# A change to a kernel

A Trainium2 kernel in Tile. Each change is traced through the code before it is run; then its result is given, and at the end why.

## The inputs

From the reference program:

~~~python
D_MODEL = 2048
BATCH = 1
SEQ = 256
DEPTH = 1
N_DIFF_HEADS = 8
DIFF_QK_DIM = 64
DIFF_V_DIM = 2 * DIFF_QK_DIM
N_DSA_HEADS = 8
DSA_HEAD_DIM = 128
N_IDX_HEADS = 16
IDX_DIM = 64
INDEX_TOPK = 256
D_FF = ((8 * D_MODEL // 3 + 255) // 256) * 256
ROPE_THETA = 500000.0
ROPE_FRACTION = 4
Q_BLOCK = 128
ADA_CHUNKS = 6
RMS_EPS = 1e-6
DIFF_Q = N_DIFF_HEADS * 2 * DIFF_QK_DIM
DIFF_K = N_DIFF_HEADS * 2 * DIFF_QK_DIM
DIFF_V = N_DIFF_HEADS * DIFF_V_DIM
DSA_Q = N_DSA_HEADS * DSA_HEAD_DIM
DSA_K = DSA_HEAD_DIM
DSA_V = DSA_HEAD_DIM
IDX_Q = N_IDX_HEADS * IDX_DIM
IDX_K = IDX_DIM
IDX_W = N_IDX_HEADS
PROJ_SIZES = (DIFF_Q, DIFF_K, DIFF_V, DSA_Q, DSA_K, DSA_V, IDX_Q, IDX_K, IDX_W)
PROJ_TOTAL = sum(PROJ_SIZES)
MIX_WIDTH = DIFF_V + N_DSA_HEADS * DSA_HEAD_DIM
N_HEADS = 16
QK_NOPE_DIM = 128
ROPE_DIM = 64
V_HEAD_DIM = 128
Q_LORA_RANK = 512
KV_LORA_RANK = 512
MLA_WIDTH = N_HEADS * V_HEAD_DIM
CONV_WIDTH = D_MODEL
CONV_K = 3
ROPE_THETA_2 = 10000.0
BLOCK_Q = 128
def setup_inputs(seed=0):
    out = dict(first_inputs(seed))
    for name, value in second_inputs(seed + 1).items():
        if name != "x":
            out[name + "_2"] = value
    return out
def setup_inputs(seed=0):
    import zlib
    import numpy as np
    out = dict(_drawn_inputs(seed))
    spreads = {}
    factors = {'lambda_q1': 8.0, 'q_a_norm_g_2': 8.0, 'kv_a_norm_g_2': 8.0, 'post_norm_g_2': 4.022}
    for name, (base, spread) in spreads.items():
        noise = np.random.default_rng([zlib.crc32(name.encode()), seed]).standard_normal(out[name].shape)
        drawn = base * np.exp(spread * noise) if base else spread * noise
        out[name] = __import__('jax').numpy.asarray(drawn.astype(out[name].dtype))
    for name, factor in factors.items():
        out[name] = (out[name] * factor).astype(out[name].dtype)
    return out
~~~

## The kernel

This version passes the check below. Parts that the changes do not touch are left out, as marked.

~~~python
import math
from collections import deque
from contextlib import ExitStack
import concourse.bass as bass
import concourse.tile as tile
from concourse import mybir
from concourse._compat import with_exitstack
F32 = mybir.dt.float32
R32 = mybir.dt.float32r
BF = mybir.dt.bfloat16
I32 = mybir.dt.int32
AF = mybir.ActivationFunctionType
OP = mybir.AluOpType
AX = mybir.AxisListType
P = 128
D = 2048
EPS = 1e-6
NEG = -1.0e30
TWO_PI = 2.0 * math.pi
MAGIC = 12582912.0
CW1 = 6.28125
CW2 = 0.0019350051879882812
CW3 = 3.0199159819e-07
PI_LO = 3.1415925
N_RAW, N_SPLIT, LOOK = 4, 4, 3
WAIT = 4.84
POLL = 1.0
DLAT, NEAR = 1.0, 1
class Handle:
    def __init__(self):
        self.done = False
@with_exitstack
def kernel_body(ctx: ExitStack, tc: tile.TileContext, a, freq, out):
    nc = tc.nc
    ctx.enter_context(nc.allow_low_precision("operands split exactly into two parts"))
    cst = ctx.enter_context(tc.tile_pool(name="cst", bufs=1))
    bigp = ctx.enter_context(tc.tile_pool(name="big", bufs=1))
    rawp = ctx.enter_context(tc.tile_pool(name="raw", bufs=1))
    whp = ctx.enter_context(tc.tile_pool(name="wh", bufs=N_SPLIT))
    wlp = ctx.enter_context(tc.tile_pool(name="wl", bufs=N_SPLIT))
    wk = ctx.enter_context(tc.tile_pool(name="wk", bufs=4))
    smp = ctx.enter_context(tc.tile_pool(name="sm", bufs=20))
    psm = ctx.enter_context(tc.tile_pool(name="psm", bufs=3, space=bass.MemoryType.PSUM))
    psx = ctx.enter_context(tc.tile_pool(name="psx", bufs=1, space=bass.MemoryType.PSUM))
    drp = ctx.enter_context(tc.tile_pool(name="drp", bufs=1, space=bass.MemoryType.DRAM))
    ctx.enter_context(tc.manual_schedule())
    V, A, G = nc.vector, nc.scalar, nc.gpsimd
    clock = {"t": 0.0}
    class PE:
        @staticmethod
        def matmul(o, l, r, **kw):
            n = 1
            for d in r.shape[1:]:
                n *= d
            clock["t"] += n * (4.0 if r.dtype == F32 else 1.0) / 2400.0 * (0.25 if l.shape[1] == 32 else 1.0)
            return nc.tensor.matmul(o, l, r, **kw)
        @staticmethod
        def transpose(o, i, idn):
            clock["t"] += 0.109
            return nc.tensor.transpose(o, i, idn)
    T = PE
    slots = deque(range(14))
    slot_of = {}
    def big(name, shape=(P, 8, 256), dt=F32):
        if not slots:
            reclaim()
        i = slots.popleft()
        t = bigp.tile(list(shape), dt, name=name, tag=f"b{i}")
        slot_of[name] = i
        return t
    def free(*names):
        for n in names:
            slots.append(slot_of.pop(n))
    def wtile(shape=(P, 512), dt=F32, tag="w", bufs=4, name="w"):
        return wk.tile(list(shape), dt, name=name, tag=tag, bufs=bufs)
    def hold(name="hold"):
        return wtile(tag="hold", bufs=2, name=name)
    def small(n, name="sm"):
        t = smp.tile([P, 16], F32, name=name, tag="s")
        return t[:, :n]
    state = {"ada_free": False, "flip": 0, "sc_free": True, "mflip": 0}
    def mm_bank():
        if state["sc_free"]:
            state["mflip"] = (state["mflip"] + 1) % 5
            if state["mflip"] >= 3:
                return psx.tile([P, 512], F32, name="mm", tag="sc", bufs=2)
        return psm.tile([P, 512], F32, name="mm", tag="mm")
    def set_state(k, v):
        state[k] = v
    def tp_bank():
        if state["ada_free"]:
            state["flip"] = (state["flip"] + 1) % 3
            if state["flip"] == 0:
                return psx.tile([P, 512], F32, name="tpb", tag="ada")
        return psx.tile([P, 512], F32, name="tp", tag="tp", bufs=2)
    def sc_bank():
        return psx.tile([P, 512], F32, name="sc", tag="sc", bufs=2)
    bg = []
    H = {}
    def step_gen(e):
        try:
            d = next(e[0])
            e[1] = max(e[1], clock["t"] - 1.0) + (WAIT if d is None else d)
            return True
        except StopIteration:
            e[2].done = True
            return False
    def spawn(gen, name=None):
        h = Handle()
        if name is not None:
            H[name] = h
        e = [gen, clock["t"], h]
        if step_gen(e):
            bg.append(e)
        return h
    def tick(jump=False):
        if jump and bg:
            clock["t"] = max(clock["t"], min(e[1] for e in bg))
        for e in sorted(bg, key=lambda e: e[1]):
            while e[1] <= clock["t"]:
                if not step_gen(e):
                    bg.remove(e)
                    break
    def mark(name):
        H[name] = Handle()
        H[name].done = True
    def require(names, where):
        while not all(x in H and H[x].done for x in names):
            assert bg, (names, where)
            tick(True)
    def flush():
        while bg:
            tick(True)
    def done(*names):
        return all(x in H and H[x].done for x in names)
    class Grp:
        def __init__(self, name, w, c0, n, kcs, lhs, post, need=None, ts=(0, 1), begin=1, end=1):
            self.name, self.w, self.c0, self.n, self.kcs = name, w, c0, n, list(kcs)
            self.lhs, self.post, self.need = lhs, post, need
            self.ts, self.begin, self.end = ts, begin, end
            self.ps = {}
# ... lines 142 to 165 left out
    def reclaim():
        for r in ring:
            if r[0] == "big":
                ring.remove(r)
                slots.append(r[1])
                lent["now"] -= 1
                return True
        return False
    def lend(n):
        lent["max"] = n
        while lent["now"] > n and reclaim():
            pass
    def release(it):
        ring.append(it["res"])
        lend(lent["max"])
    def run(steps):
# ... lines 182 to 201 left out
        def pump_dma():
            while pos["dma"] < len(items):
# ... lines 204 to 211 left out
                if it["res"][0] == "raw":
                    it["tile"] = rawp.tile([P, 2048], F32, name="raw", tag=f"raw{it['res'][1]}")
                else:
                    it["tile"] = bigp.tile([P, 2048], F32, name="rawb", tag=f"b{it['res'][1]}")
# ... lines 216 to 228 left out
        def pump_split(cur):
            while pos["split"] < len(units):
# ... lines 231 to 241 left out
                wh = whp.tile([P, 2, 512], R32, name="wh", tag="wh")
                wl = wlp.tile([P, 2, 512], R32, name="wl", tag="wl")
# ... lines 244 to 297 left out
    def keep_warm(g, t):
        if t in g.ps:
            return
        g.ps[t] = mm_bank()
        for _ in range(12):
            nc.tensor.matmul(g.ps[t], negi, caus[:, None, :].to_broadcast([P, 4, P]), start=True, stop=True,
                             skip_group_check=True)
# ... lines 305 to 317 left out
    def call(fn):
        return {"kind": "call", "fn": fn}
    def pipe(items, stages, offs, every):
        ev = sorted((i * every + offs[j], -j, i) for i in range(len(items)) for j in range(len(stages)))
        t = 0.0
        for tt, j, i in ev:
            if tt > t:
                yield tt - t
                t = tt
            stages[-j](items[i])
    v1 = wtile(tag="P", bufs=4, name="v1")
# ... lines 329 to 344 left out
    ident = cst.tile([P, P], F32, name="ident")
    G.memset(ident, 0.0)
    G.affine_select(ident, ident, pattern=[[1, P]], base=0, channel_multiplier=-1,
                    compare_op=OP.not_equal, fill=1.0)
    negi = cst.tile([P, P], BF, name="negi")
    V.tensor_scalar(negi, ident, NEG, None, op0=OP.mult)
    caus = cst.tile([P, P], BF, name="caus")
    G.memset(caus, 1.0)
    G.affine_select(caus, caus, pattern=[[1, P]], base=0, channel_multiplier=-1,
                    compare_op=OP.is_gt, fill=0.0)
    mhalf = cst.tile([P, 16], F32, name="mhalf")
    G.memset(mhalf, -0.5)
    zk = cst.tile([P, 2, 256], F32, name="zk")
    G.memset(zk, 0.0)
    col1 = cst.tile([P, P], F32, name="col1")
# ... lines 360 to 362 left out
    csil = cst.tile([P, 16], F32, name="csil")
    A.activation(csil, col1[:, 0:16], AF.Silu)
    ones32 = cst.tile([P, 32], F32, name="ones32")
    G.memset(ones32, 1.0)
    def crep(kc):
        return csil[:, kc:kc + 1].to_broadcast([P, 32])
    def rope(x3, rot, t, dst=None):
        o, h, f = ROPE[rot]
        n = x3.shape[1]
        ta = wtile(name="ra")[:, :n * rot].rearrange("p (n r) -> p n r", r=rot)
        tb = wtile(name="rb")[:, :n * rot].rearrange("p (n r) -> p n r", r=rot)
        c = rcos[:, t, f:f + h][:, None, None, :].to_broadcast([P, n, 2, h])
        s1 = rsin[:, t, o:o + h][:, None, :].to_broadcast([P, n, h])
        s2 = rsin[:, t, o + h:o + rot][:, None, :].to_broadcast([P, n, h])
        V.tensor_mul(ta.rearrange("p n (s h) -> p n s h", s=2), x3.rearrange("p n (s h) -> p n s h", s=2), c)
        V.tensor_mul(tb[:, :, 0:h], x3[:, :, h:rot], s1)
        V.tensor_mul(tb[:, :, h:rot], x3[:, :, 0:h], s2)
        V.tensor_add(x3 if dst is None else dst, ta, tb)
    NF = 56
    ROPE = {16: (0, 8, 0), 32: (16, 16, 8), 64: (48, 32, 24)}
    col2 = cst.tile([P, 64], F32, name="col2")
    gdiff = cst.tile([P, 1], F32, name="gdiff")
    rcos = cst.tile([P, 2, NF], F32, name="rcos")
    rsin = cst.tile([P, 2, 112], F32, name="rsin")
    nlam = cst.tile([P, 1], F32, name="nlam")
    pos = cst.tile([P, 4], I32, name="pos")
    def tables():
        v2 = wtile(tag="P", bufs=4, name="v2")[:, :P]
# ... lines 391 to 449 left out
    def rstd_of(ssq, n, width, name="rstd"):
        k = ssq.shape[1]
        v = small(k, name + "v")
        V.tensor_scalar(v, ssq, 1.0 / width, EPS, op0=OP.mult, op1=OP.add)
        r = small(k, name)
        G.tensor_tensor(r, v, mhalf[:, :k], op=OP.pow)
        return r
    def sum4(s4, name="ssum"):
        r = small(1, name)
        V.tensor_reduce(r, s4, axis=AX.X, op=OP.add)
        return r
    def quad_transpose(src, pb=None):
        pb = pb if pb is not None else tp_bank()
        n = src.shape[1] // P
        for j in range(n):
            T.transpose(pb[:, j * P:(j + 1) * P], src[:, j * P:(j + 1) * P], ident)
        return pb[:, :n * P].rearrange("p (c q) -> p c q", q=P)
    def part(pair, kc):
        return pair[kc // 8], kc % 8
    def hilo_lhs(hi, lo):
        def f(kc, t):
            return (hi[kc // 8][:, kc % 8, t * P:(t + 1) * P], lo[kc // 8][:, kc % 8, t * P:(t + 1) * P])
        return f
    def mk_pair(name):
        return ([big(f"{name}h0", dt=R32), big(f"{name}h1", dt=R32)],
                [big(f"{name}l0", dt=R32), big(f"{name}l1", dt=R32)])
    def free_pair(name):
        free(f"{name}h0", f"{name}h1", f"{name}l0", f"{name}l1")
    def put_quad(pair, q, t, src, scale=None):
        hi, lo = pair
        k = 4 * q
        h = hi[k // 8][:, k % 8:k % 8 + 4, t * P:(t + 1) * P]
        l = lo[k // 8][:, k % 8:k % 8 + 4, t * P:(t + 1) * P]
        if scale is None:
            A.activation(h, src, AF.Copy)
            V.tensor_sub(l, src, h)
        else:
            A.activation(h, src, AF.Copy, scale=scale)
            V.scalar_tensor_tensor(l, src, scale, h, op0=OP.mult, op1=OP.subtract)
    FLIP = 8.0
    n_flip = [0]
    def flip_out(src, n=512, wait=2.0, scr=None):
        n_flip[0] += 1
        dr = drp.tile([P, 512], F32, name=f"flip{n_flip[0]}")
        if scr is None:
            scr = wtile(tag="PT", bufs=2, name="scr")
        v = scr[:, :n]
        V.transpose(v if len(src.shape) == 2 else v.rearrange("p (h d) -> p h d", h=src.shape[1]), src)
        yield wait
        for i in range(4):
            d = bass.AP(tensor=dr.tensor, offset=dr.offset + 32 * i, ap=[[P, 32], [32 * P, n // 32], [1, 32]])
            nc.sync.dma_start(d, scr[32 * i:32 * i + 32, :n].rearrange("p (b r) -> p b r", r=32))
        yield FLIP
        return dr
    def flip_in(dr, dst, b0=0, step=4, p0=0, n=P):
        s = bass.AP(tensor=dr.tensor, offset=dr.offset + b0 * 32 * P + p0 * P,
                    ap=[[P, n], [step * 32 * P, dst.shape[1]], [1, P]])
        nc.sync.dma_start(dst, s)
    def flip_quad(src, dst=None, scr=None):
        dr = yield from flip_out(src, 512, 2.0, scr)
        if dst is None:
            dst = wtile(tag="P", bufs=4, name="fm").rearrange("p (c q) -> p c q", q=P)
        flip_in(dr, dst)
        yield FLIP
        return dst
    def ada_item(load, use, after=lambda: None):
        return {"kind": "ada", "item": {"kind": "ada", "load": load, "use": use}, "after": after}
    w_ada = a["w_ada"][0]
    nT = []
    CH = [(0, 2), (2, 2), (4, 4), (8, 4), (12, 4)]
    hid = {}
    Acol = cst.tile([P, 16], F32, name="Acol")
    tcol = cst.tile([P, 16], F32, name="tcol")
    Afcol = cst.tile([P, 16], F32, name="Afcol")
    tfcol = cst.tile([P, 16], F32, name="tfcol")
    def ada_chunk(ci):
        k0, nk = CH[ci]
        w = nk * P
        per = 1024 // w
        st = {}
        def mk(i):
            def load(tl):
                v = tl.rearrange("p (s c n) -> p s c n", s=2, n=w)
                for s in range(2):
                    nc.sync.dma_start(v[:, s], w_ada[i * per * P:(i + 1) * per * P,
                                                     s * D + k0 * P:s * D + k0 * P + w]
                                      .rearrange("(c p) n -> p c n", p=P))
            def use(tl):
                if i == 0:
                    st["ps"] = psx.tile([P, 512], F32, name="ada", tag="ada")
                v = tl.rearrange("p (s c n) -> p s c n", s=2, n=w)
                for c in range(per):
                    kc = i * per + c
                    for s in range(2):
                        r = 32 * (s + 2 * (c % 2))
                        T.matmul(st["ps"][r:r + 32, :w], crep(kc), v[:, s, c, :],
                                 start=kc < 2, stop=kc >= 14, tile_position=(0, r),
                                 skip_group_check=True)
            def after():
                if (i + 1) * per == 16:
                    spawn(ada_chunk_fin(ci, st["ps"]), f"h{ci}")
            return ada_item(load, use, after)
        return [mk(i) for i in range(16 // per)]
    def ada_chunk_fin(ci, ps):
        k0, nk = CH[ci]
# ... lines 555 to 557 left out
        yield 3.0
        pb = quad_transpose(sb[:, :w])
        c2_ = small(16, "c2")
        c2 = c2_[:, :2 * nk].rearrange("p (k g) -> p k g", g=2)
# ... lines 562 to 586 left out
    def ada_full(which, fin, engs="P" * 16):
# ... lines 588 to 590 left out
        def mk(kc):
            def load(tl):
                nc.sync.dma_start(tl, w_ada[kc * P:(kc + 1) * P, which * D:(which + 1) * D])
            def rows(lhs, src, first, last):
                if first and firstp is None:
                    st["ps"] = tp_bank()
                elif first:
                    st["ps"] = psx.tile([P, 512], F32, name="ada", tag="ada")
                for j in range(4):
                    T.matmul(st["ps"][32 * j:32 * j + 32, :], lhs, src[:, 512 * j:512 * (j + 1)],
                             start=first, stop=last, tile_position=(0, 32 * j), skip_group_check=True)
            def use(tl):
                if engs[kc] == "P":
                    rows(crep(kc), tl, kc == firstp, kc == 15 and not away)
                elif kc == away[0]:
                    st["acc"] = big(f"adacc{which}", (P, D))
                    V.tensor_scalar(st["acc"], tl, csil[:, kc:kc + 1], None, op0=OP.mult)
                else:
                    V.scalar_tensor_tensor(
                        st["acc"], tl, csil[:, kc:kc + 1], st["acc"], op0=OP.mult, op1=OP.add)
            def finish():
                if away:
                    yield 7.0
                    rows(ones32, st["acc"], firstp is None, True)
                    free(f"adacc{which}")
                yield from fin(st["ps"])
            def after():
                if kc == 15:
                    spawn(finish(), f"ada{which}")
            return ada_item(load, use, after)
        return [mk(kc) for kc in range(16)]
    def col_fin(dst, boff, scale_g=None):
        def gen(ps):
            sb = wtile(name="adasb")
            A.activation(sb, ps, AF.Copy)
            yield 4.13
            pb = quad_transpose(sb)
            d = dst.rearrange("p (j b) -> p b j", b=4)
            V.tensor_copy(d, pb[:, :, 0:P:32])
            V.tensor_add(dst, dst, col1[:, boff:boff + 16])
            if scale_g is not None:
                V.scalar_tensor_tensor(dst, dst, 1.0, col1[:, scale_g:scale_g + 16], op0=OP.add,
                                       op1=OP.mult)
        return gen
    def row_fin(name, which, gname):
        def gen(ps):
# ... lines 637 to 654 left out
            line = drp.tile([4, 512], F32, name=f"line{name}")
# ... lines 656 to 663 left out
    ssx = cst.tile([P, 2, 4], F32, name="ssx")
# ... lines 665 to 671 left out
        A.activation(wtile(name="junk"), xs, AF.Square, accum_out=ssx[:, 0, q:q + 1])
    nT.extend([big("nT0"), big("nT1")])
    for t in range(2):
# ... lines 675 to 680 left out
        for q in range(4):
            xs = x_t[t][:, 512 * q:512 * (q + 1)]
            V.tensor_scalar(xs, xs, r, None, op0=OP.mult)
            pb = quad_transpose(xs)
            d = nT[q // 2][:, 4 * (q % 2):4 * (q % 2) + 4, t * P:(t + 1) * P]
            if q % 4 == 3:
                V.tensor_copy(d, pb)
            else:
                A.activation(d, pb, AF.Copy)
        for i in (2 * t, 2 * t + 1):
# ... lines 691 to 700 left out
    def acc_ap(c0, n, t):
        if c0 < D:
            return acc["A", (c0 % 1024) // 512][:, t, c0 // 1024, :]
        if c0 < 2 * D:
            return acc["VS"[c0 // 1024 - 2]][:, t, c0 % 1024:c0 % 1024 + n]
        return acc["C", t][:, c0 - 2 * D:c0 - 2 * D + n]
    w_in = a["w_in"][0]
    def post_acc(c0, n, first):
        def post(t, ps):
            d = acc_ap(c0, n, t)
            if first:
                A.activation(d, ps, AF.Copy)
            elif t == 0:
                V.tensor_add(d, ps, d)
            else:
                w = wtile(name="pa")
                A.activation(w[:, :n], ps, AF.Copy)
                G.tensor_add(d, w[:, :n], d)
            yield 0
        return post
    lhs1 = lambda kc, t: (hid["hi"][kc // 8][:, kc % 8, t * P:(t + 1) * P],
                          hid["lo"][kc // 8][:, kc % 8, t * P:(t + 1) * P])
    IDX_G = [(4352, 512), (4864, 296), (5160, 296)]
    S_G = [(4096, 256), (3072, 512), (3584, 512)]
    D_G = [(1024, 512), (0, 512), (2048, 512), (1536, 512), (512, 512), (2560, 512)]
    def win_groups(cols, kcs, first, tag):
        s = []
        for c0, n in cols:
            g = Grp(f"win{c0}_{tag}", w_in, c0, n, kcs, lhs1, post_acc(c0, n, first),
                    need=lambda ks, t: [f"h.{k // 2 * 2}" for k in ks])
            s += g.steps()
        return s
    iws = cst.tile([P, 2, 16], F32, name="iws")
    def idx_gen():
        iqT = big("iqT")
        for t in range(2):
            rope(acc["C", t][:, 256:1344].rearrange("p (n d) -> p n d", d=64)[:, :, 0:16], 16, t)
# ... lines 738 to 743 left out
            T.transpose(pb[:, :P], ikd[:, :P], ident)
            A.activation(zk[0:64, 0, t * P:(t + 1) * P], pb[0:64, :P], AF.Copy)
            A.activation(zk[64:128, 1, t * P:(t + 1) * P], pb[64:128, :P], AF.Copy)
            yield 2.0
            for q in range(2):
                pb = quad_transpose(acc["C", t][:, 256 + 512 * q:768 + 512 * q])
                A.activation(iqT[:, 4 * q:4 * q + 4, t * P:(t + 1) * P], pb, AF.Copy)
                yield 2.0
        I = [acc["C", t][:, 1360:1616] for t in range(2)]
        live = {}
        def s0(it):
            t, p = it
            nk = P * (t + 1)
            b = sc_bank()
            live[it] = b
            T.matmul(b[:, :2 * nk].rearrange("p (j k) -> p j k", j=2), iqT[:, p, t * P:(t + 1) * P],
                     zk[:, :, :nk], start=True, stop=True)
        def s1(it):
            t, p = it
            nk = P * (t + 1)
            r = wtile(tag="P", bufs=4, name="rel")
            A.activation(r[:, :2 * nk], live[it][:, :2 * nk], AF.Relu)
            live[it] = r
        def s2(it):
            t, p = it
            nk = P * (t + 1)
            r = live.pop(it)
            d = I[t][:, :nk]
            for j in range(2):
                w = iws[:, t, 2 * p + j:2 * p + j + 1]
                x = r[:, j * nk:(j + 1) * nk]
                if p == 0 and j == 0:
                    V.tensor_scalar(d, x, w, None, op0=OP.mult)
                else:
                    V.scalar_tensor_tensor(d, x, w, d, op0=OP.mult, op1=OP.add)
        yield from pipe([(t, p) for t in range(2) for p in range(8)], [s0, s1, s2], [0.0, 0.8, 2.42], 2.0)
        free("iqT")
        M = hid["M01"]
        for t in range(2):
# ... lines 783 to 795 left out
    def softmax_stage(b, nk, scale, name):
        b3 = b[:, :2 * nk].rearrange("p (j k) -> p j k", j=2)
        nm = small(2, "nm")
        V.tensor_reduce(nm, b3, axis=AX.X, op=OP.max, negate=True)
        V.tensor_scalar(nm, nm, scale, None, op0=OP.mult)
        pt = wtile(tag="P", bufs=4, name=name)
        p3 = pt[:, :2 * nk].rearrange("p (j k) -> p j k", j=2)
        sm = small(2, "sums")
        for j in range(2):
            A.activation(p3[:, j, :], b3[:, j, :], AF.Exp, bias=nm[:, j:j + 1], scale=scale,
                         accum_out=sm[:, j:j + 1])
        return p3, sm
    def dsa_prep():
        sqT = big("sqT")
        hid["sqT"] = sqT
        for t in range(2):
# ... lines 812 to 814 left out
            for q in range(2):
                pb = quad_transpose(acc["S"][:, t, 512 * q:512 * (q + 1)])
                A.activation(sqT[:, 4 * q:4 * q + 4, t * P:(t + 1) * P], pb, AF.Copy)
                yield 2.07
            pb = quad_transpose(acc["C", t][:, 0:P])
            A.activation(acc["C", 0][:, 1616 + t * P:1616 + (t + 1) * P], pb[:, 0, :], AF.Copy)
            yield 2.07
        free("accS")
    def dsa_gen():
# ... lines 824 to 830 left out
        def sA(it):
            t, p = it
            nk = P * (t + 1)
            b = sc_bank()
            b3 = b[:, :2 * nk].rearrange("p (j k) -> p j k", j=2)
            T.matmul(b3, negi, M[:, t, :nk][:, None, :].to_broadcast([P, 2, nk]), start=True, stop=False,
                     skip_group_check=True)
            for j in range(2):
                T.matmul(b3[:, j, :], sqT[:, 2 * p + j, t * P:(t + 1) * P], skT[:, :nk],
                         start=False, stop=True, skip_group_check=True)
            live[it] = b
        def sB(it):
            t, p = it
            live[it] = softmax_stage(live[it], P * (t + 1), scale, "p")
        def sC(it):
            p3, sm = live[it]
            r = small(2, "rs")
            V.reciprocal(r, sm)
            for j in range(2):
                V.tensor_scalar(p3[:, j, :], p3[:, j, :], r[:, j:j + 1], None, op0=OP.mult)
# ... lines 851 to 863 left out
        def sE(it):
# ... lines 865 to 875 left out
            V.tensor_sub(ml[:, 4 * q:4 * q + 4, t * P:(t + 1) * P], pb3, h)
        yield from pipe([(t, p) for t in range(2) for p in range(4)], [sA, sB, sC, sD, sE],
                        [0.0, 0.68, 2.38, 8.5, 10.79], 3.2)
        free("sqT", "accC0", "accC1")
    def diff_gen():
        while not done("dsa"):
            yield POLL
        kTz = {}
        dqT = big("dqT")
        scale = 64 ** -0.5
        live = {}
        def sA(it):
            t, h = it
            nk = P * (t + 1)
            b = sc_bank()
            b3 = b[:, :2 * nk].rearrange("p (j k) -> p j k", j=2)
            T.matmul(b3, dqT[:, h, t * P:(t + 1) * P], kTz[h // 4][:, h % 4, :, :nk], start=True, stop=False,
                     skip_group_check=True)
            T.matmul(b3[:, :, t * P:nk], negi, caus[:, None, :].to_broadcast([P, 2, P]),
                     start=False, stop=True, skip_group_check=True)
            live[it] = b
        def sB(it):
            t, h = it
            live[it] = softmax_stage(live[it], P * (t + 1), scale, "p")
        def sC(it):
            p3, sm = live[it]
            r = small(2, "rs")
            V.reciprocal(r, sm)
            V.tensor_mul(r[:, 1:2], r[:, 1:2], nlam)
            V.tensor_scalar(p3[:, 0, :], p3[:, 0, :], r[:, 0:1], None, op0=OP.mult)
            V.scalar_tensor_tensor(p3[:, 0, :], p3[:, 1, :], r[:, 1:2], p3[:, 0, :], op0=OP.mult, op1=OP.add)
        def sD(it):
            t, h = it
            p3, _ = live.pop(it)
            if h % 2 == 0:
                live["PT", t, h // 2] = wtile(tag="PT", bufs=2, name="pt")
            pt = live["PT", t, h // 2]
            pb = tp_bank()
            for kt in range(t + 1):
                T.transpose(pb[:, kt * P:(kt + 1) * P], p3[:, 0, kt * P:(kt + 1) * P], ident)
            o = (h % 2) * 256
            A.activation(pt[:, o:o + P * (t + 1)], pb[:, :P * (t + 1)], AF.Copy)
        def sE(it):
# ... lines 919 to 922 left out
            for hh in range(h - 3, h + 1):
                pt = live["PT", t, hh // 2]
                for kt in range(t + 1):
                    o = (hh % 2) * 256 + kt * P
                    T.matmul(pb[:, (hh % 4) * P:(hh % 4 + 1) * P], pt[:, o:o + P],
                             acc["V"][:, kt, hh * P:(hh + 1) * P], start=kt == 0, stop=kt == t,
                             skip_group_check=True)
            o_sb = wtile(name="osb")
            A.activation(o_sb, pb, AF.Copy)
# ... lines 932 to 945 left out
        def sG(it):
            t, h = it
            if h % 4 != 3:
                return
            q = h // 4
            pb = quad_transpose(live.pop(("o", it)))
            hh = mh[:, 4 * q:4 * q + 4, t * P:(t + 1) * P]
            A.activation(hh, pb, AF.Copy, scale=gdiff)
            V.scalar_tensor_tensor(ml[:, 4 * q:4 * q + 4, t * P:(t + 1) * P], pb, gdiff, hh, op0=OP.mult,
                                   op1=OP.subtract)
# ... lines 956 to 984 left out
    def start_idx():
        require(["tables"], "idx")
        set_state("sc_free", False)
        hid["M01"] = wtile((P, 2, 256), BF, tag="hold", bufs=2, name="M01")
        spawn(idx_gen(), "idx")
    def start_dsa():
        spawn(dsa_prep(), "dsaprep")
        spawn(dsa_gen(), "dsa")
    def win_over():
        free_pair("h1")
    def start_diff():
        spawn(diff_gen(), "diff")
# ... lines 997 to 1022 left out
    sso = cst.tile([P, 2, 4], F32, name="sso")
    ssf = cst.tile([P, 2, 4], F32, name="ssf")
    mo = [None, None]
    xr = [None, None]
    def mo_alloc():
        lend(3)
        win_over()
        hid["mo"] = True
        for t in range(2):
            mo[t] = big(f"mo{t}", (P, D))
    def x_reload():
        for t in range(2):
            xr[t] = big(f"xr{t}", (P, D))
            G.dma_start(xr[t], a["x"][0, t * P:(t + 1) * P, :])
    def post_o1(g):
        def post(t, ps):
            A.activation(mo[t][:, 512 * g:512 * (g + 1)], ps, AF.Copy)
            yield 0
        return post
    def post_norm_in(dst, ss, g, gain, fin):
        def post(t, ps):
            d = dst[t][:, 512 * g:512 * (g + 1)]
            V.tensor_add(d, ps, d)
            A.activation(wtile(name="junk"), d, AF.Square, accum_out=ss[:, t, g:g + 1])
            (V if g == 3 else G).tensor_mul(d, d, hid[gain][:, 512 * g:512 * (g + 1)])
            yield 0
            if g == 3:
                yield from fin(t)
        return post
    def resid(t, q, r, src, x):
        xs = x[t][:, 512 * q:512 * (q + 1)]
        V.scalar_tensor_tensor(xs, src[t][:, 512 * q:512 * (q + 1)], r, xs, op0=OP.mult, op1=OP.add)
        return xs
    def put_split(pair, q, t, m3, eng):
        hi, lo = pair
        k = 4 * q
        h = hi[k // 8][:, k % 8:k % 8 + 4, t * P:(t + 1) * P]
        if eng is A:
            A.activation(h, m3, AF.Copy)
        else:
            V.tensor_copy(h, m3)
        V.tensor_sub(lo[k // 8][:, k % 8:k % 8 + 4, t * P:(t + 1) * P], m3, h)
# ... lines 1065 to 1104 left out
    def after_o():
        free("mh0", "ml0", "mh1", "ml1")
    DFF = 5632
# ... lines 1108 to 1112 left out
    def post_gate(g):
        def post(t, ps):
            sil[t] = hold("sil")
            A.activation(sil[t], ps, AF.Silu)
            yield 0
        return post
    def post_up(g, q, last):
        def post(t, ps):
            w = wtile(name="act")
            V.tensor_mul(w, ps, sil[t])
            if q < last:
                m3 = yield from flip_quad(w)
            else:
                yield
                m3 = quad_transpose(w)
            put_quad(hid["act"], q, t, m3)
        return post
    def act_alloc():
        if "act" not in hid:
            hid["act"] = mk_pair("act")
    def ff_alloc():
        for t in range(2):
            ffacc[t] = big(f"ffacc{t}", (P, D))
    def post_down(g, p):
        def post(t, ps):
            d = ffacc[t][:, 512 * g:512 * (g + 1)]
            if p == 0:
                A.activation(d, ps, AF.Copy)
            else:
                V.tensor_add(d, ps, d)
            yield 0
        return post
    x2d = drp.tile([2 * P, D], F32, name="x2d")
    def park(t):
        G.dma_start(x2d[t * P:(t + 1) * P, :], xr[t])
    r3 = cst.tile([P, 2, 2], F32, name="r3")
    def fin_f(t):
# ... lines 1150 to 1156 left out
        for q in range(4):
            pb = quad_transpose(xs[q])
            m3 = wtile(name="hm").rearrange("p (c q) -> p c q", q=P)
            if q % 2:
                V.tensor_mul(m3, pb, col1[:, 112 + 4 * q:116 + 4 * q][:, :, None].to_broadcast([P, 4, P]))
            else:
                for j in range(4):
                    k = 4 * q + j
                    A.activation(m3[:, j, :], pb[:, j, :], AF.Copy, scale=col1[:, 112 + k:113 + k])
            put_split(hid["h3"], q, t, m3, A)
            if q < 2:
                xs.append(resid(t, q + 2, r, ffacc, xr))
# ... lines 1169 to 1179 left out
    def rel_mo():
        free("mo0", "mo1", "Ga")
        ff_alloc()
    lhs_act = lambda p: (lambda kc, t: hilo_lhs(*hid["act"])(kc - 4 * parts[p][0], t))
    fsteps = []
    for p, (g0, ng) in enumerate(parts):
# ... lines 1186 to 1188 left out
        for g in range(g0, g0 + ng):
            if g == 1:
                fsteps.append(call(rel_mo))
            for nm, w, post in (("gate", w_gate, post_gate(g)), ("up", w_up, post_up(g, g - g0, ng - 1))):
                fsteps += Grp(f"{nm}{g}", w, 512 * g, 512, range(16), lhs2, post,
                              need=lambda ks, t: [f"h2.{t}.{k // 4}" for k in ks],
                              begin=2 if nm + str(g) == "gate0" else 1).steps()
        for g in range(4):
            post = post_down(g, p) if p < 2 else post_norm_in(ffacc, ssf, g, "Gf", fin_f)
            def need(ks, t, p=p, g0=g0):
                r = [f"up{k // 4}.{t}" for k in ks]
                return r + (["ada5"] if p == 2 else [])
            fsteps += Grp(f"down{p}_{g}", w_down, 512 * g, 512, range(4 * g0, 4 * (g0 + ng)), lhs_act(p),
                          post, need=need, end=3 if (p, g) == (2, 3) else 1).steps()
    nf = len(fsteps) // 4
    steps += gate_f[:6] + merge(fsteps[:nf], gate_f[6:], 0.9)
# ... lines 1205 to 1208 left out
    krope = cst.tile([P, 2, 64], F32, name="krope")
    cks = {}
    def start2a():
        free_pair("act")
        hid["qaT"] = big("qaT", dt=R32)
    def start2():
        free("ffacc0", "ffacc1", "xr0", "xr1", "Gf")
        hid["ckT"] = big("ckT", dt=R32)
    def lora_norm(x, dst, goff, t):
        ss = small(1, "lss")
        A.activation(wtile(name="junk"), x, AF.Square, accum_out=ss)
        r = rstd_of(ss, 1, 512)
        V.tensor_scalar(x, x, r, None, op0=OP.mult)
        go = flip_quad(x, None, wtile(tag="P", bufs=4, name="scr"))
        d = next(go)
        mark(f"turned{goff}.{t}")
        yield d
        m3 = yield from go
        V.tensor_mul(m3, m3, col2[:, goff:goff + 4][:, :, None].to_broadcast([P, 4, P]))
        h = dst[:, 0:4, t * P:(t + 1) * P]
        A.activation(h, m3, AF.Copy)
        V.tensor_sub(dst[:, 4:8, t * P:(t + 1) * P], m3, h)
    def post_qa(t, ps):
        w = hold("qa")
        A.activation(w, ps, AF.Copy)
        if "qaT" not in hid:
            start2a()
        while not done(f"r3.{t}"):
            yield POLL
        V.tensor_scalar(w, w, r3[:, t, 0:1], None, op0=OP.mult)
        yield from lora_norm(w, hid["qaT"], 0, t)
    def post_ck0(t, ps):
        require([f"r3.{t}", "turned0.0", "turned0.1"], "ck0")
        cks[t] = hold("ck")
        A.activation(cks[t][:, 0:288], ps, AF.Copy, scale=r3[:, t, 0:1])
        yield 0
    def post_ck1(t, ps):
        A.activation(cks[t][:, 288:512], ps[:, 0:224], AF.Copy, scale=r3[:, t, 0:1])
        V.tensor_scalar(krope[:, t, :], ps[:, 224:288], r3[:, t, 0:1], None, op0=OP.mult)
        yield
        yield from lora_norm(cks[t], hid["ckT"], 4, t)
        yield
        rope(krope[:, t:t + 1, :], 64, t)
        kd = wtile(name="kd")
        V.tensor_copy(kd[:, :P].rearrange("p (r d) -> p r d", r=2),
                      krope[:, t:t + 1, :].to_broadcast([P, 2, 64]))
        dr = yield from flip_out(kd[:, :P], P)
        flip_in(dr, zk[0:64, 0:1, t * P:(t + 1) * P], 0, 4, 0, 64)
        flip_in(dr, zk[64:128, 1:2, t * P:(t + 1) * P], 0, 4, 64, 64)
        yield FLIP
    steps += Grp("qa", w_in2, 0, 512, range(16), lhs3, post_qa, need=need3, begin=4).steps()
# ... lines 1260 to 1262 left out
    C_IN, B_GATE, C_GATE, Z_CONV = 3136, 5184, 7232, 9280
    G_MLA, G_CONV, Z_MLA = 11328, 13376, 1088
    uT = {}
    mtok = {}
    def conv_alloc():
        hid["y"] = mk_pair("y")
    def post_cin(t, ps):
        sil[t] = hold("ci")
        A.activation(sil[t], ps, AF.Copy, scale=r3[:, t, 0:1])
        yield 0
    def post_cgate(g):
        def post(t, ps):
# ... lines 1275 to 1279 left out
            u = uT[g]
            yield from flip_quad(w, u[:, 0, :, t * P:(t + 1) * P])
            if t == 1:
                for j in range(4):
# ... lines 1284 to 1291 left out
    def post_zconv(t, ps):
        sil[t] = hold("zc")
        A.activation(sil[t], ps, AF.Silu, scale=r3[:, t, 0:1])
        yield 0
# ... lines 1296 to 1322 left out
    def yc_alloc():
        for t in range(2):
            yc[t] = big(f"yc{t}", (P, D))
    def post_oconv(g):
        def post(t, ps):
            A.activation(yc[t][:, 512 * g:512 * (g + 1)], ps, AF.Copy)
            yield 0
        return post
# ... lines 1331 to 1336 left out
    def kv_alloc():
        free_pair("y")
        for i in range(2):
            knT[i] = big(f"knT{i}")
            vt[i] = big(f"vt{i}", (P, D))
    def q_alloc():
        free("ckT")
        for i in range(2):
            qnT[i] = big(f"qnT{i}", (P, 16, P))
        hid["qrT"] = big("qrT")
    def lat_lhs(nm):
        return lambda kc, t: (hid[nm][:, kc, t * P:(t + 1) * P], hid[nm][:, 4 + kc, t * P:(t + 1) * P])
    def post_kv(g):
        def post(t, ps):
            p3 = ps.rearrange("p (h d) -> p h d", h=2)
            kw = wtile(name="kw")
            k3 = kw[:, :256].rearrange("p (h d) -> p h d", h=2)
            V.tensor_copy(k3, p3[:, :, 0:P])
            A.activation(vt[t][:, 256 * g:256 * (g + 1)].rearrange("p (h d) -> p h d", h=2),
                         p3[:, :, P:2 * P], AF.Copy)
            yield
            pb = quad_transpose(kw[:, :256])
            h = 2 * g
            A.activation(knT[h // 8][:, h % 8:h % 8 + 2, t * P:(t + 1) * P], pb, AF.Copy)
        return post
    def post_q(g):
        def post(t, ps):
            p3 = ps.rearrange("p (h d) -> p h d", h=2)
            qw = wtile(tag="P", bufs=4, name="qw")
# ... lines 1366 to 1372 left out
            T.transpose(pb[:, 256:384], qw[:, 384:512], ident)
            V.tensor_copy(hid["qrT"][:, g, t * P:(t + 1) * P], pb[:, 256:384])
            A.activation(qnT[t][:, 2 * g:2 * g + 2, :], pb[:, 0:256].rearrange("p (c q) -> p c q", q=P), AF.Copy)
        return post
# ... lines 1377 to 1385 left out
    at = [None, None]
    def mla_gen():
        while not done(*[f"{n}{g}.{t}" for n in ("kvb", "qb") for g in range(8) for t in range(2)]):
            yield POLL
        free("qaT")
        scale = 1.0 / math.sqrt(192.0)
        live = {}
        qrT = hid["qrT"]
        def sA(it):
            t, p = it
            if p == 0:
                at[t] = big(f"at{t}", (P, D))
            nk = P * (t + 1)
            b = sc_bank()
            b3 = b[:, :2 * nk].rearrange("p (j k) -> p j k", j=2)
            T.matmul(b3, qrT[:, p, t * P:(t + 1) * P], zk[:, :, :nk], start=True, stop=False,
                     skip_group_check=True)
            for j in range(2):
                h = 2 * p + j
                T.matmul(b3[:, j, :], qnT[t][:, h, :], knT[h // 8][:, h % 8, :nk], start=False, stop=False,
                         skip_group_check=True)
            T.matmul(b3[:, :, t * P:nk], negi, caus[:, None, :].to_broadcast([P, 2, P]),
                     start=False, stop=True, skip_group_check=True)
            live[it] = b
        def sB(it):
            t, p = it
            p3, sm = softmax_stage(live[it], P * (t + 1), scale, "p")
            if p % 2 == 0:
                live["r", t, p // 2] = small(4, "rs4")
            V.reciprocal(live["r", t, p // 2][:, 2 * (p % 2):2 * (p % 2) + 2], sm)
            live[it] = p3
            if t == 0 and p == 7:
                free("qnT0")
        def sC(it):
            t, p = it
            p3 = live.pop(it)
            pt = wtile(tag="PT", bufs=2, name="pt")
            live["PT", t, p] = pt
            pb = tp_bank()
            for j in range(2):
                for kt in range(t + 1):
                    o = (j * (t + 1) + kt) * P
                    T.transpose(pb[:, o:o + P], p3[:, j, kt * P:(kt + 1) * P], ident)
            A.activation(pt[:, :2 * (t + 1) * P], pb[:, :2 * (t + 1) * P], AF.Copy)
        def sD(it):
# ... lines 1431 to 1434 left out
            for pp in (p - 1, p):
                pt = live.pop(("PT", t, pp))
                for j in range(2):
                    h = 2 * pp + j
                    for kt in range(t + 1):
                        o = (j * (t + 1) + kt) * P
                        T.matmul(pb[:, (h % 4) * P:(h % 4 + 1) * P], pt[:, o:o + P],
                                 vt[kt][:, h * P:(h + 1) * P], start=kt == 0, stop=kt == t,
                                 skip_group_check=True)
            r = live.pop(("r", t, p // 2))
            V.tensor_mul(at[t][:, 512 * (p // 2):512 * (p // 2 + 1)].rearrange("p (h d) -> p h d", h=4),
                         pb.rearrange("p (h d) -> p h d", h=4),
                         r[:, :, None].to_broadcast([P, 4, P]))
        yield from pipe([(t, p) for t in range(2) for p in range(8)], [sA, sB, sC, sD],
                        [0.0, 0.84, 5.4, 6.35], 7.0)
        set_state("sc_free", True)
        free("qnT1", "qrT", "knT0", "knT1", "vt0", "vt1")
    def start_mla():
        set_state("sc_free", False)
        spawn(mla_gen(), "mla")
    def post_gconv(g):
        def post(t, ps):
            th = wtile(name="thc")
            A.activation(th, ps, AF.Tanh, scale=r3[:, t, 1:2])
            y = yc[t][:, 512 * g:512 * (g + 1)]
            V.scalar_tensor_tensor(y, th, 1.0, y, op0=OP.add, op1=OP.mult)
            yield 0
        return post
    def post_z(g):
        def post(t, ps):
            th = wtile(name="thz")
            A.activation(th, ps, AF.Tanh, scale=r3[:, t, 1:2])
            V.scalar_tensor_tensor(th, th, 1.0, ps, op0=OP.add, op1=OP.mult)
            yield 0
            if "att" not in hid:
                while not done("mla"):
                    yield POLL
                if "att" not in hid:
                    hid["att"] = mk_pair("att")
            d = at[t][:, 512 * g:512 * (g + 1)]
            V.scalar_tensor_tensor(d, d, r3[:, t, 1:2], th, op0=OP.mult, op1=OP.mult)
            if g:
                m3 = yield from flip_quad(d)
            else:
                yield
                m3 = quad_transpose(d)
            put_quad(hid["att"], g, t, m3)
        return post
    gsteps = []
    for g in range(4):
        gsteps += Grp(f"gconv{g}", w_in2, G_CONV + 512 * g, 512, range(16), lhs3, post_gconv(g)).steps()
    for q in qsteps:
        steps += q
    steps += [call(start_mla)] + gsteps
    for g in range(4):
        steps += Grp(f"zmla{g}", w_in2, Z_MLA + 512 * g, 512, range(16), lhs3, post_z(g),
                     need=(lambda ks, t: ["mla"]) if g else None).steps()
    thm = [None, None]
    def thm_alloc():
        for t in range(2):
            thm[t] = big(f"thm{t}", (P, D))
    def post_gmla(g):
        def post(t, ps):
            A.activation(thm[t][:, 512 * g:512 * (g + 1)], ps, AF.Tanh, scale=r3[:, t, 1:2])
            yield 0
        return post
# ... lines 1501 to 1503 left out
    def mer_alloc():
        free_pair("h3")
        free("at0", "at1")
        hid["mer"] = mk_pair("mer")
    def post_omla(g):
        def post(t, ps):
            d = thm[t][:, 512 * g:512 * (g + 1)]
            V.scalar_tensor_tensor(d, d, 1.0, ps, op0=OP.add, op1=OP.mult)
            V.tensor_add(d, d, yc[t][:, 512 * g:512 * (g + 1)])
            if g < 3:
                m3 = yield from flip_quad(d)
            else:
                yield
                m3 = quad_transpose(d)
            put_quad(hid["mer"], g, t, m3, 0.5)
        return post
    lhs_att = lambda kc, t: hilo_lhs(*hid["att"])(kc, t)
# ... lines 1521 to 1526 left out
    ssz = cst.tile([P, 2, 4], F32, name="ssz")
    def out_alloc():
        free_pair("att")
        ap = a["post_norm_g_2"]
        hid["gp"] = big("gp", (P, D))
        G.dma_start(hid["gp"], bass.AP(tensor=ap.tensor, offset=ap.offset, ap=[[0, P], [1, D]]))
        for t in range(2):
            x2[t] = big(f"x2{t}", (P, D))
            G.dma_start(x2[t], x2d[t * P:(t + 1) * P, :])
    def ot_alloc():
        for t in range(2):
            ot[t] = big(f"ot{t}", (P, D))
    def post_out(g):
        def post(t, ps):
            s = slice(512 * g, 512 * (g + 1))
            A.activation(wtile(name="junk"), ps, AF.Square, accum_out=ssz[:, t, g:g + 1])
            if g == 3:
                r = rstd_of(sum4(ssz[:, t, :]), 1, D)
            V.tensor_mul(ot[t][:, s], ps, hid["gp"][:, s])
            yield 0
            if g == 3:
                for q in range(4):
                    s = slice(512 * q, 512 * (q + 1))
                    V.scalar_tensor_tensor(ot[t][:, s], ot[t][:, s], r, x2[t][:, s], op0=OP.mult, op1=OP.add)
                    nc.sync.dma_start(out[0, t * P:(t + 1) * P, s], ot[t][:, s])
# ... lines 1552 to 1559 left out
_INS = ["x", "c", "positions", "w_ada", "b_ada", "g_attn_pre", "g_attn_post", "g_ffn_pre", "g_ffn_post",
# ... lines 1561 to 1563 left out
def kernel(**inputs):
# ... lines 1565 to 1571 left out
    for name in _INS:
        v = _np.ascontiguousarray(inputs[name])
        arrays[f"in_{name}_dram"] = v
        aps[name] = nc.dram_tensor(f"in_{name}_dram", v.shape, _mybir.dt.from_np(v.dtype),
                                   kind="ExternalInput").ap()
    def inv(theta, rot):
        e = _np.arange(0, rot, 2, dtype=_np.float32) / _np.float32(rot)
        return (_np.float64(theta) ** (-e.astype(_np.float64))).astype(_np.float32)
# ... lines 1580 to 1582 left out
    freq = nc.dram_tensor("in_freq_dram", fr.shape, _mybir.dt.float32, kind="ExternalInput").ap()
    out = nc.dram_tensor("out_0_dram", (1, 256, 2048), _mybir.dt.float32, kind="ExternalOutput").ap()
# ... lines 1585 to 1589 left out
~~~

## The check

Each version is built for the chip and then run in the instruction-level simulator with its race detector on. The run must end, and the outputs must be finite and agree with the reference within bounds. A version can fail by a data race, a semaphore race, a deadlock, NaN or inf, wrong values, a read of memory that it has not written, or a refusal by the build. The simulator fills memory that was never written with NaN and refuses most reads of bytes that still belong to an earlier tile. Tile gives a tile its slot at its first write; tiles of one tag take their slots in the order in which the code first writes them, while other ready work may be reordered; a deadlock over slots is found when the kernel is built.

## Change 1, to the kernel above

~~~diff
--- before.py
+++ after.py
@@ -52,7 +52,8 @@
             n = 1
             for d in r.shape[1:]:
                 n *= d
-            clock["t"] += n * (4.0 if r.dtype == F32 else 1.0) / 2400.0 * (0.25 if l.shape[1] == 32 else 1.0)
+            clock["t"] += n * (4.0 if r.dtype == F32 else 1.0) / 2400.0 * (
+                0.25 if l.shape[1] == 32 else 0.5 if l.shape[0] == 64 else 1.0)
             return nc.tensor.matmul(o, l, r, **kw)
         @staticmethod
         def transpose(o, i, idn):
@@ -75,6 +76,11 @@
         return wk.tile(list(shape), dt, name=name, tag=tag, bufs=bufs)
     def hold(name="hold"):
         return wtile(tag="hold", bufs=2, name=name)
+    def half_scores(b3, q, k, last):
+        for j in range(2):
+            s = slice(64 * j, 64 * (j + 1))
+            T.matmul(b3[:, j, :], q[s], k[s, j, :], start=True, stop=last, tile_position=(64 * j, 0),
+                     skip_group_check=True)
     def small(n, name="sm"):
         t = smp.tile([P, 16], F32, name=name, tag="s")
         return t[:, :n]
@@ -756,8 +762,11 @@
             nk = P * (t + 1)
             b = sc_bank()
             live[it] = b
-            T.matmul(b[:, :2 * nk].rearrange("p (j k) -> p j k", j=2), iqT[:, p, t * P:(t + 1) * P],
-                     zk[:, :, :nk], start=True, stop=True)
+            b3 = b[:, :2 * nk].rearrange("p (j k) -> p j k", j=2)
+            if t:
+                half_scores(b3, iqT[:, p, t * P:(t + 1) * P], zk[:, :, :nk], True)
+            else:
+                T.matmul(b3, iqT[:, p, t * P:(t + 1) * P], zk[:, :, :nk], start=True, stop=True)
         def s1(it):
             t, p = it
             nk = P * (t + 1)
@@ -889,8 +898,11 @@
             nk = P * (t + 1)
             b = sc_bank()
             b3 = b[:, :2 * nk].rearrange("p (j k) -> p j k", j=2)
-            T.matmul(b3, dqT[:, h, t * P:(t + 1) * P], kTz[h // 4][:, h % 4, :, :nk], start=True, stop=False,
-                     skip_group_check=True)
+            if t:
+                half_scores(b3, dqT[:, h, t * P:(t + 1) * P], kTz[h // 4][:, h % 4, :, :nk], False)
+            else:
+                T.matmul(b3, dqT[:, h, t * P:(t + 1) * P], kTz[h // 4][:, h % 4, :, :nk], start=True,
+                         stop=False, skip_group_check=True)
             T.matmul(b3[:, :, t * P:nk], negi, caus[:, None, :].to_broadcast([P, 2, P]),
                      start=False, stop=True, skip_group_check=True)
             live[it] = b
@@ -1398,8 +1410,11 @@
             nk = P * (t + 1)
             b = sc_bank()
             b3 = b[:, :2 * nk].rearrange("p (j k) -> p j k", j=2)
-            T.matmul(b3, qrT[:, p, t * P:(t + 1) * P], zk[:, :, :nk], start=True, stop=False,
-                     skip_group_check=True)
+            if t:
+                half_scores(b3, qrT[:, p, t * P:(t + 1) * P], zk[:, :, :nk], False)
+            else:
+                T.matmul(b3, qrT[:, p, t * P:(t + 1) * P], zk[:, :, :nk], start=True, stop=False,
+                         skip_group_check=True)
             for j in range(2):
                 h = 2 * p + j
                 T.matmul(b3[:, j, :], qnT[t][:, h, :], knT[h // 8][:, h % 8, :nk], start=False, stop=False,
~~~

### Trace

1. The diff, hunk by hunk.
- `PE.matmul`: the Python clock charges 0.5 when `l.shape[0] == 64`. It touches no memory; it changes the pacing of background generators.
- `half_scores`: new helper. Two matmuls with K = 64, tile positions (0,0) and (64,0), output `b3[:, j, :]`, both `start=True`.
- `idx_gen.s0`: for t = 1, uses the helper on `iqT`, `zk` and a bank of tag "sc", with `last` True.
- `diff_gen.sA`: for t = 1, uses the helper on `dqT`, `kTz` and an "sc" bank, with `last` False, before the causal mask matmul.
- `mla_gen.sA`: for t = 1, uses the helper on `qrT`, `zk` and an "sc" bank, before the `qnT` and mask matmuls.

2. Clock. A 64-row operand is charged half. With N = 256 at fp32 the old single matmul had 512 columns: 512·4/2400 = 0.853. The new pair costs 2·256·4/2400·0.5 = 0.427. Later background steps may be emitted at other points, but the data dependencies are still tracked by Tile. Parts of `run` are left out and are not guessed at. Nothing here decides the result.

3. Operand shapes. For t = 1, `nk = 256` and `b3` is [128, 2, 256].
- j = 0: s = 0:64, `q[s]` is [64, 128], `k[s, 0, :]` is [64, 256], output is [128, 256] in columns 0..255.
- j = 1: s = 64:128, `k[s, 1, :]` starts at partition 64, output is in columns 256..511.
Stationary and moving operands start on the same partition, and row positions 0 and 64 match those starts, as the Trainium skill on TensorE requires. The output starts at partition 0, matching column 0. The operands are legal.

4. Are the right bytes read? For the indexer, `A.activation(zk[0:64, 0, ...], pb[0:64, :P], AF.Copy)` and the line for `zk[64:128, 1, ...]` write the two non-zero blocks, for both t, before the pipe. The helper reads just these blocks and drops the two zero blocks set by `G.memset(zk, 0.0)`. In the MLA stage, `flip_in(dr, zk[0:64, 0:1, ...])` and `flip_in(dr, zk[64:128, 1:2, ...])` refill the same blocks. The sum over K is unchanged. The fill of `kTz` is left out, so its layout is not judged. For `zk` this closes.

5. Which banks do the two outputs use? `b = sc_bank()` is one [P, 512] fp32 tile: 512·4 = 2048 bytes, exactly one bank. Columns 0..255 and 256..511 are its two halves, so both row tiles write the same bank, over all 128 partitions and therefore all four quadrants. `iqT[s, ...]` has 128 columns, so neither matmul leaves a quadrant out.

6. Does anything order these two writes? First trip of the indexer with t = 1 is it = (1, 0): j = 0 is issued at (0,0) and j = 1 at (64,0), with no instruction between them. A middle trip, (1, 4), and the last, (1, 7), are the same with another `iqT` column. They use disjoint row groups, the case where packed matmuls run concurrently: the Trainium skill's TensorE page gives about 4 ns between the starts of such tiles. Each streams 256 fp32 columns, far longer than 4 ns. Both are on the TensorE queue, and Tile gives two TensorE instructions queue order only.

7. Is queue order enough? The MATMULs start and complete in program order, yet that does not keep their write streams apart. The Trainium skill's PSUM page says different row tiles cannot access one bank at the same time, that software must synchronise them, and that two such writes into one bank × quadrant raise the collision error at four or more fp32 columns per matmul. Here there are 256. Disjoint columns do not help, because the collision is by bank × quadrant. The helper has no wait and no second PSUM tile. So the two matmuls of every t = 1 trip of `idx_gen` conflict in their bank.

8. Does the passing code contain a similar pair? The `ada` matmuls use `tile_position=(0, r)`: column tiles, each writing 32 separate partitions. Different quadrants of one bank may be written together, so those do not conflict. The helper's row tiles write the same partitions and lack this separation.

9. A second question: the accumulation bits. In the helper j = 0 starts with `start=True` and sets bits on columns 0..255. Then j = 1, also `start=True`, clears the bits of the whole bank on all four quadrants and sets 256..511. In the indexer nothing accumulates afterwards, so its data would survive, collision aside. In `diff_gen` the mask matmul writes `b3[:, :, 128:256]` with `start=False`: for j = 0, columns 128..255 have clear bits, so the mask overwrites the scores of the second key tile with 0 or -1e30. For j = 1 it adds correctly.

10. In `mla_gen` with t = 1, the `qnT` matmul for j = 0 (`start=False`) meets clear bits on all of columns 0..255 and overwrites them: the rope part of every even head is lost. Its bits are then set, and the mask adds. For j = 1 the rope part stays. The values remain finite, because masked entries are still large and negative and the exponentials stay bounded. This is a certain numeric fault, independent of the collision.

11. Neighbouring access on other engines. `s1` reads the bank with ScalarE, and `softmax_stage` with VectorE then ScalarE. Those are cross-engine pairs on one tile, which Tile serialises. For t = 0, `else` keeps the old single matmul. Both close.

12. Weighing. Two faults stand. The row-tile conflict in one bank (steps 5 to 7) occurs from the first t = 1 indexer trip, before any attention stage of `diff_gen`, whose first lines wait for "dsa". The cleared bits (steps 9 and 10) corrupt the scores later and would show only at the final comparison. If the detector let same-queue row tiles pass, the run would end with wrong values instead. The forecast is that the unordered writes of the two row tiles into one bank are reported first.

Verdict before the run: it fails with a data race (chance of passing: 3 in 100).

### Result

The version failed with a data race.

~~~text
PsumBankConflict: PSUM bank conflict (core 0): PE WRITE(sc_2233) and the earlier PE WRITE(sc_2233) both use PSUM bank 7, partitions 0-31, and nothing orders them: the earlier instruction is PE instruction #1095 and engine PE is only synchronized with PE instructions through #1077. PSUM collision: two Tensor Engine matmuls from different row tiles (stationary operands at SBUF partitions 0 and 64, tiling mode 64x128) write the same PSUM bank quadrant (partitions 0-127 and 0-127) without ordering. The PE array runs different row tiles of one tiling mode concurrently; on trn2 this is NRT error 1004 (PSUM_COLLISION) at 4 or more fp32 columns per matmul and silently wrong sums at 1-2 columns.
Prior Instruction I-2234 :  PE Matmult wait:S[Activation_49]>=176 out=[dt.float32@sc_2233_set:[[512, 128], [1, 256]]] in=[dt.float32@zk_111_set:[[512, 64], [1, 256]], dt.float32@iqT_1854_set+128:[[2048, 64], [1, 128]]] start_tensor_calc=True stop_tensor_calc=True tile_size=(64, 128) tile_position=(0, 0) 
Current Instruction I-2235 :  PE Matmult out=[dt.float32@sc_2233_set+256:[[512, 128], [1, 256]]] in=[dt.float32@zk_111_set+33024:[[512, 64], [1, 256]], dt.float32@iqT_1854_set+131200:[[2048, 64], [1, 128]]] start_tensor_calc=True stop_tensor_calc=True tile_size=(64, 128) tile_position=(64, 0)  update:S[PE_49]+=8
~~~

## Trying a fix

Steps 5 to 7 found this fault: `half_scores` puts tile positions (0, 0) and (64, 0), I-2234 and I-2235, into `sc_2233`, bank 7. The repair tried here gives each row tile its own bank. That also removes the bit clearing of steps 9 and 10 in `diff_gen` and `mla_gen`.

~~~diff
--- before.py
+++ after.py
@@ -77,9 +77,11 @@
     def hold(name="hold"):
         return wtile(tag="hold", bufs=2, name=name)
-    def half_scores(b3, q, k, last):
+    def half_scores(q, k, last):
+        bs = [sc_bank()[:, :k.shape[2]] for _ in range(2)]
         for j in range(2):
             s = slice(64 * j, 64 * (j + 1))
-            T.matmul(b3[:, j, :], q[s], k[s, j, :], start=True, stop=last, tile_position=(64 * j, 0),
+            T.matmul(bs[j], q[s], k[s, j, :], start=True, stop=last, tile_position=(64 * j, 0),
                      skip_group_check=True)
+        return bs
     def small(n, name="sm"):
         t = smp.tile([P, 16], F32, name=name, tag="s")
@@ -761,16 +763,17 @@
             t, p = it
             nk = P * (t + 1)
-            b = sc_bank()
-            live[it] = b
-            b3 = b[:, :2 * nk].rearrange("p (j k) -> p j k", j=2)
             if t:
-                half_scores(b3, iqT[:, p, t * P:(t + 1) * P], zk[:, :, :nk], True)
+                live[it] = half_scores(iqT[:, p, t * P:(t + 1) * P], zk[:, :, :nk], True)
             else:
+                b = sc_bank()
+                b3 = b[:, :2 * nk].rearrange("p (j k) -> p j k", j=2)
                 T.matmul(b3, iqT[:, p, t * P:(t + 1) * P], zk[:, :, :nk], start=True, stop=True)
+                live[it] = [b3[:, 0, :], b3[:, 1, :]]
         def s1(it):
             t, p = it
             nk = P * (t + 1)
             r = wtile(tag="P", bufs=4, name="rel")
-            A.activation(r[:, :2 * nk], live[it][:, :2 * nk], AF.Relu)
+            for j in range(2):
+                A.activation(r[:, j * nk:(j + 1) * nk], live[it][j], AF.Relu)
             live[it] = r
         def s2(it):
@@ -804,7 +807,7 @@
         yield 4.9
     def softmax_stage(b, nk, scale, name):
-        b3 = b[:, :2 * nk].rearrange("p (j k) -> p j k", j=2)
         nm = small(2, "nm")
-        V.tensor_reduce(nm, b3, axis=AX.X, op=OP.max, negate=True)
+        for j in range(2):
+            V.tensor_reduce(nm[:, j:j + 1], b[j], axis=AX.X, op=OP.max, negate=True)
         V.tensor_scalar(nm, nm, scale, None, op0=OP.mult)
         pt = wtile(tag="P", bufs=4, name=name)
@@ -812,5 +815,5 @@
         sm = small(2, "sums")
         for j in range(2):
-            A.activation(p3[:, j, :], b3[:, j, :], AF.Exp, bias=nm[:, j:j + 1], scale=scale,
+            A.activation(p3[:, j, :], b[j], AF.Exp, bias=nm[:, j:j + 1], scale=scale,
                          accum_out=sm[:, j:j + 1])
         return p3, sm
@@ -848,5 +851,5 @@
                 T.matmul(b3[:, j, :], sqT[:, 2 * p + j, t * P:(t + 1) * P], skT[:, :nk],
                          start=False, stop=True, skip_group_check=True)
-            live[it] = b
+            live[it] = [b3[:, 0, :], b3[:, 1, :]]
         def sB(it):
             t, p = it
@@ -897,14 +900,16 @@
             t, h = it
             nk = P * (t + 1)
-            b = sc_bank()
-            b3 = b[:, :2 * nk].rearrange("p (j k) -> p j k", j=2)
             if t:
-                half_scores(b3, dqT[:, h, t * P:(t + 1) * P], kTz[h // 4][:, h % 4, :, :nk], False)
+                bs = half_scores(dqT[:, h, t * P:(t + 1) * P], kTz[h // 4][:, h % 4, :, :nk], False)
             else:
+                b = sc_bank()
+                b3 = b[:, :2 * nk].rearrange("p (j k) -> p j k", j=2)
                 T.matmul(b3, dqT[:, h, t * P:(t + 1) * P], kTz[h // 4][:, h % 4, :, :nk], start=True,
                          stop=False, skip_group_check=True)
-            T.matmul(b3[:, :, t * P:nk], negi, caus[:, None, :].to_broadcast([P, 2, P]),
-                     start=False, stop=True, skip_group_check=True)
-            live[it] = b
+                bs = [b3[:, 0, :], b3[:, 1, :]]
+            for j in range(2):
+                T.matmul(bs[j][:, t * P:nk], negi, caus[:, :], start=False, stop=True,
+                         skip_group_check=True)
+            live[it] = bs
         def sB(it):
             t, h = it
@@ -1409,18 +1414,19 @@
                 at[t] = big(f"at{t}", (P, D))
             nk = P * (t + 1)
-            b = sc_bank()
-            b3 = b[:, :2 * nk].rearrange("p (j k) -> p j k", j=2)
             if t:
-                half_scores(b3, qrT[:, p, t * P:(t + 1) * P], zk[:, :, :nk], False)
+                bs = half_scores(qrT[:, p, t * P:(t + 1) * P], zk[:, :, :nk], False)
             else:
+                b = sc_bank()
+                b3 = b[:, :2 * nk].rearrange("p (j k) -> p j k", j=2)
                 T.matmul(b3, qrT[:, p, t * P:(t + 1) * P], zk[:, :, :nk], start=True, stop=False,
                          skip_group_check=True)
+                bs = [b3[:, 0, :], b3[:, 1, :]]
             for j in range(2):
                 h = 2 * p + j
-                T.matmul(b3[:, j, :], qnT[t][:, h, :], knT[h // 8][:, h % 8, :nk], start=False, stop=False,
+                T.matmul(bs[j], qnT[t][:, h, :], knT[h // 8][:, h % 8, :nk], start=False, stop=False,
                          skip_group_check=True)
-            T.matmul(b3[:, :, t * P:nk], negi, caus[:, None, :].to_broadcast([P, 2, P]),
-                     start=False, stop=True, skip_group_check=True)
-            live[it] = b
+                T.matmul(bs[j][:, t * P:nk], negi, caus[:, :], start=False, stop=True,
+                         skip_group_check=True)
+            live[it] = bs
         def sB(it):
             t, p = it
~~~

The two live "sc" tiles occupy different banks, so the row tiles cannot collide and neither `start=True` clears the other's bits. PSUM still totals eight banks. Each t = 1 item now needs both "sc" slots, so its scores must be read before the next item writes: the printed offsets 0.8 and 0.84 ensure this, and those of `diff_gen` likely do. The left-out `kTz` fill and full-array accumulation after row tiles are the remaining risks, judged small. Chance of passing: 83 in 100.

The patched version passed the check.

The run confirms that the row tiles of `half_scores` no longer conflict and that the outputs agree with the reference; it was not run on a chip. The patch cures the fault and keeps the split. Given up is the double buffering of "sc" at t = 1, since one item takes both slots. At t = 1 the two banks are separate tiles, so the masks, `Relu` and the maxima go per j. At t = 0, and for the maxima of `dsa_gen`, both halves still lie in one tile, so the split was not needed there. The forecast guessed at the left-out offsets of `diff_gen`.

## Why change 1 failed

The rule that decides is in the Trainium skill's PSUM page: different row tiles may not write one bank × quadrant at the same time, and software must order them. Queue order is not enough. Before the change, one full-height matmul wrote both halves of each bank, so there was no second row tile.

A chip would be harmed: 256 fp32 columns is above the 4 at which the message and the skill state error 1004. No run on a chip is shown.

The trace in hindsight. Steps 5 to 7 decided it.

Recounts hold: 512·4/2400 = 0.853, 2·256·4/2400·0.5 = 0.427, 512·4 = 2048 bytes.

The result settles that the checker treats the pair as unordered, and that it is met first in the indexer.

The second fault, the second `start=True` clearing the first half's bits (steps 9 and 10), follows from the zero-region rule but no run showed it alone. The patched version lacks it: at t = 1 each `start=True` opens its own bank, and at t = 0 one matmul with `start=True` covers both halves.

Step 4 left `kTz` open, as its fill is not printed. The pass makes it likely that its blocks are laid out as the split assumes. Step 10's "The values remain finite" rests on argument only and is not run.

To carry over. When matmuls run as different row tiles of one tiling mode, as after a split of one matmul along its partitions, check that their outputs do not share a PSUM bank × quadrant without a wait or an explicit drain; disjoint columns do not separate them. Check too whether a second `start=True` in that bank clears the bits of a group that is still to be accumulated.
